# A change to a kernel

A Trainium2 kernel in raw Bass for eight cores. Each change is traced through the code before it is run; then its result is given, and at the end why.

## The inputs

From the reference program:

~~~python
D_MODEL = 2048
BATCH = 4
SEQ = 2048
DEPTH = 1
N_META = 16
S5_WIDTH = 1024
S5_GROUP = 16
S5_GROUPS = S5_WIDTH // S5_GROUP
S5_STATE = 64
N_DIR = 2
CONV_WIDTH = 1024
CONV_K = 3
FFN_HIDDEN = ((math.ceil(8 * D_MODEL / 3) + 255) // 256) * 256
IN_COLS = S5_WIDTH + 3 * CONV_WIDTH + 2 * D_MODEL
RMS_EPS = 1e-6
DT_MIN = 1e-3
DT_MAX = 1e-1
LAM_RE_MAX = -1e-4
kernel_name = 'hybrid_s5_shortconv_gated_encoder_block'
def setup_inputs(seed: int = 0) -> dict:
    key = jax.random.key(seed)
    ks = jax.random.split(key, 32)
    f32 = jnp.float32
    G, P, Q = S5_GROUPS, S5_STATE, S5_GROUP
    def nrm(k, shape, scale):
        return jax.random.normal(k, shape, f32) * scale
    x = nrm(ks[0], (BATCH, SEQ, D_MODEL), 1.0)
    meta = nrm(ks[1], (N_META, D_MODEL), 1.0)
    g_mix_pre = 1.0 + nrm(ks[2], (DEPTH, D_MODEL), 0.02)
    g_mix_post = 1.0 + nrm(ks[3], (DEPTH, D_MODEL), 0.02)
    g_ffn_pre = 1.0 + nrm(ks[4], (DEPTH, D_MODEL), 0.02)
    g_ffn_post = 1.0 + nrm(ks[5], (DEPTH, D_MODEL), 0.02)
    w_in = nrm(ks[6], (DEPTH, D_MODEL, IN_COLS), D_MODEL ** -0.5)
    gate_b = nrm(ks[7], (DEPTH, 2 * D_MODEL), 0.01)
    n_idx = jnp.arange(P, dtype=f32)
    lam_re = -0.5 + nrm(ks[8], (DEPTH, N_DIR, G, P), 0.01)
    lam_im = math.pi * n_idx + nrm(ks[9], (DEPTH, N_DIR, G, P), 0.01)
    log_dt = jax.random.uniform(ks[10], (DEPTH, N_DIR, G), f32,
                                math.log(DT_MIN), math.log(DT_MAX))
    b_re = nrm(ks[11], (DEPTH, N_DIR, G, P, Q), (2.0 * Q) ** -0.5)
    b_im = nrm(ks[12], (DEPTH, N_DIR, G, P, Q), (2.0 * Q) ** -0.5)
    c_re = nrm(ks[13], (DEPTH, N_DIR, G, Q, P), (2.0 * P) ** -0.5)
    c_im = nrm(ks[14], (DEPTH, N_DIR, G, Q, P), (2.0 * P) ** -0.5)
    d_skip = nrm(ks[15], (DEPTH, S5_WIDTH), 1.0)
    w_glu = nrm(ks[16], (DEPTH, S5_WIDTH, S5_WIDTH), S5_WIDTH ** -0.5)
    b_glu = nrm(ks[17], (DEPTH, S5_WIDTH), 0.01)
    w_s_up = nrm(ks[18], (DEPTH, S5_WIDTH, D_MODEL), S5_WIDTH ** -0.5)
    conv_w = nrm(ks[19], (DEPTH, CONV_K, CONV_WIDTH), CONV_K ** -0.5)
    conv_b = nrm(ks[20], (DEPTH, CONV_WIDTH), 0.01)
    w_c_up = nrm(ks[21], (DEPTH, CONV_WIDTH, D_MODEL), CONV_WIDTH ** -0.5)
    w_o = nrm(ks[22], (DEPTH, D_MODEL, D_MODEL), D_MODEL ** -0.5)
    w_ffn_in = nrm(ks[23], (DEPTH, D_MODEL, 2 * FFN_HIDDEN), D_MODEL ** -0.5)
    w_ffn_out = nrm(ks[24], (DEPTH, FFN_HIDDEN, D_MODEL), FFN_HIDDEN ** -0.5)
    return {'x': x, 'meta': meta, 'g_mix_pre': g_mix_pre, 'g_mix_post': g_mix_post,
            'g_ffn_pre': g_ffn_pre, 'g_ffn_post': g_ffn_post, 'w_in': w_in, 'gate_b': gate_b,
            'lam_re': lam_re, 'lam_im': lam_im, 'log_dt': log_dt, 'b_re': b_re, 'b_im': b_im,
            'c_re': c_re, 'c_im': c_im, 'd_skip': d_skip, 'w_glu': w_glu, 'b_glu': b_glu,
            'w_s_up': w_s_up, 'conv_w': conv_w, 'conv_b': conv_b, 'w_c_up': w_c_up,
            'w_o': w_o, 'w_ffn_in': w_ffn_in, 'w_ffn_out': w_ffn_out}
~~~

## The kernel

This version passes the check below. Parts that the changes do not touch are left out, as marked.

~~~python
import math
from contextlib import ExitStack
import numpy as np
import ml_dtypes
import concourse.bass as bass
import concourse.mybir as mybir
from concourse.ap import AP
from concourse.bass_utils import run_bass_kernel_spmd
F32 = mybir.dt.float32
BF16 = mybir.dt.bfloat16
I32 = mybir.dt.int32
ALU = mybir.AluOpType
AF = mybir.ActivationFunctionType
D = 2048
NTOK = 1024
NROW = 2080
NCH = 260
FFN = 5632
NFC = FFN // 128
TWO_PI = 2.0 * math.pi
SIN_S = 1.0 - 1e-5
NCORES = 8
# ... lines 23 to 28 stand in the diff
class Op:
    def __init__(self, idx, eng, fns, cost, deps, prio, dma, slot, table, lag):
        self.idx, self.eng, self.fns, self.cost, self.deps = idx, eng, fns, cost, deps
        self.prio, self.dma, self.slot, self.table, self.lag = prio, dma, slot, table, lag
        self.is_output = False
class Sched:
    ENG = ("pe", "act", "dve", "pool", "sp")
# ... lines 36 to 38 left out
    def __init__(self, nc, stack):
        self.nc, self.stack = nc, stack
        self.eng = {"pe": nc.tensor, "act": nc.scalar, "dve": nc.vector, "pool": nc.gpsimd, "sp": nc.sync}
        self.ops = []
        self.last_w, self.readers, self.seen = {}, {}, set()
        self.inherit, self.touch, self.tiles = {}, {}, []
        self.stream = "A"
        self.sub = None
    def tile(self, name, shape, dtype, addr):
        nbytes = int(np.prod(shape[1:])) * (2 if dtype == BF16 else 4)
# ... lines 49 to 71 stand in the diff
            if k in self.last_w:
                deps.add(self.last_w[k])
            if isinstance(k, tuple) and k[0] == "ps":
                for r in self.readers.get(k, ()):
# ... lines 76 to 91 stand in the diff
        n = len(self.ops)
        users = [[] for _ in range(n)]
        left = [0] * n
        for o in self.ops:
            left[o.idx] = len(o.deps)
            for d in o.deps:
                users[d].append(o.idx)
# ... lines 99 to 106 left out
        table = None
        out = []
        self.start_at = at
        while len(out) < n:
# ... lines 111 to 121 left out
            cost = o.cost
# ... lines 123 to 142 left out
    def emit(self):
# ... lines 144 to 149 left out
        def wait(e, src, val):
# ... lines 151 to 157 left out
            self.eng[e].wait_ge(sem[src] if src in cnt else dsem[src], val)
        for i in seq:
            o = self.ops[i]
            need = {}
            for d in o.deps:
                src, val = where[d]
                if need.get(src, 0) < val:
                    need[src] = val
            for src, val in sorted(need.items()):
                wait(o.eng, src, val)
            if o.dma is not None:
                if o.slot not in dsem:
                    dsem[o.slot] = self.stack.enter_context(self.nc.semaphore("d_" + o.slot))
                    dcnt[o.slot] = 0
                dcnt[o.slot] += 16
                o.fns[0](self.eng[o.eng]).then_inc(dsem[o.slot], 16)
                where[i] = (o.slot, dcnt[o.slot])
            else:
                for f in o.fns:
                    ins = f(self.eng[o.eng])
                cnt[o.eng] += 1
                ins.then_inc(sem[o.eng], 1)
                where[i] = (o.eng, cnt[o.eng])
        for o in self.ops:
# ... lines 182 to 199 stand in the diff
        kw = {} if accum is None else {"accum_out": accum}
        if func == AF.Copy and isinstance(scale, float) and scale == 1.0:
            fn = lambda e: e.copy(out=out, in_=in_)
        elif isinstance(bias, float) and bias == 0.0:
            fn = lambda e: e.activation(out=out, in_=in_, func=func, scale=scale, **kw)
        else:
            fn = lambda e: e.activation(out=out, in_=in_, func=func, bias=bias, scale=scale, **kw)
        self.add("act", [fn], cost, reads, writes, table=TABLE_SET.get(func))
    def tt(self, out, a, b, op, n, reads, writes, f=1.0):
        self.add("dve", [lambda e: e.tensor_tensor(out=out, in0=a, in1=b, op=op)], (n * f + 151) / 960.0, reads, writes)
    def stt(self, out, in0, scalar, in1, op0, op1, n, reads, writes):
        self.add("dve", [lambda e: e.scalar_tensor_tensor(out=out, in0=in0, scalar=scalar, in1=in1, op0=op0, op1=op1)],
                 (n + 151) / 960.0, reads, writes)
    def ts(self, out, in0, s1, s2, op0, op1, n, reads, writes, f=0.5):
# ... lines 214 to 221 left out
    def copy(self, out, in_, n, reads, writes, f=1.0):
# ... lines 223 to 232 left out
        S = Sched(nc, stack)
# ... lines 234 to 237 left out
def _program(nc, S):
    def din(name, shape, dt=F32):
        return nc.dram_tensor(name, list(shape), dt, kind="ExternalInput").ap()
    def scratch(name, shape, dt):
        return nc.dram_tensor(name, list(shape), dt, kind="Internal").ap()
    xseq = din("xseq", [NROW, D])
    lam_d = din("lam", [128, 192])
    pB_d = din("pB", [8, 128, 512])
    vecs_d = din("vecs", [128, 136])
    cf_d = din("cf", [128, 1412])
    cb_d = din("cb", [128, 448], BF16)
    gains_d = din("gains", [4, 128, D])
    w_in = din("w_in", [64, 128, 16 * 128])
    w_glu = din("w_glu", [128, 8 * 1024])
    w_s_up = din("w_s_up", [16, 128, 8 * 128])
    w_c_up = din("w_c_up", [16, 128, 8 * 128])
    w_o = din("w_o", [4, 128, 16 * 512])
# ... lines 255 to 263 stand in the diff
    rr = {"s": 0, "d": 0, "all": 0}
    def bank(p):
        i = pools[p][rr[p] % len(pools[p])]
        rr[p] += 1
        return ps[i], ("ps", i)
    def flat(ap):
        n = len(ap.ap) - 1
        names = "abcdef"[:n]
        return ap.rearrange("p " + " ".join(names) + " -> p (" + " ".join(names) + ")")
    cb = S.tile("cb", [128, 448], BF16, 0)
    kpos = S.tile("kpos", [128, 260], F32, 896)
    vecs = S.tile("vecs", [128, 136], F32, 1952)
    hb = S.tile("hb", [128, 40], F32, 2496)
# ... lines 277 to 280 left out
    V_GB, V_BGLU, V_CW, V_CB, V_DSK = 0, 32, 40, 64, 72
    hT = S.tile("hT", [128, 16, 1026], BF16, 3072)
    XIN = [S.tile("xin%d" % i, [128, D], F32, 35904 + 8192 * i) for i in range(3)]
    gpre = S.tile("gpre", [128, D], F32, 60480)
    XS = [S.tile("xs%d" % i, [128, D], BF16, 68672 + 4096 * i) for i in range(2)]
    wus = S.tile("wus", [128, 8, 16, 128], BF16, 76864)
    hTf = S.tile("hTf", [128, 16, 512], BF16, 109632)
# ... lines 288 to 294 stand in the diff
        slot = "xin%d" % (i % 3)
        if kind == "edge":
            S.dma("sp", xb[0:16, :], xseq[0:16, :], 131072, slot, writes=[key + (0,)])
            S.dma("sp", xb[16:32, :], xseq[NROW - 16:NROW, :], 131072, slot, writes=[key + (1,)])
# ... lines 299 to 310 stand in the diff
        kind, t = tiles[i]
        P = 32 if kind == "edge" else 128
        xb, xk = XIN[i % 3], [("xin%d" % (i % 3), 0), ("xin%d" % (i % 3), 1)]
        xs, sk = XS[i % 2], ("xs%d" % (i % 2),)
        sc, ck = small[0:P, i:i + 1], ("small", i)
        S.act(xs[0:P, :], xb[0:P, :], AF.Square, D, xk, [sk, ck], accum=sc)
        S.act(sc, sc, AF.Sqrt, 1, [ck], [ck], bias=1e-6, scale=1.0 / D)
        S.recip(sc, sc, [ck], [ck])
        S.stt(xs[0:P, :], xb[0:P, :], sc, gpre[0:P, :], ALU.mult, ALU.mult, D, xk + [ck, "gpre"], [sk])
    def trans(i):
        kind, t = tiles[i]
        xs, sk = XS[i % 2], ("xs%d" % (i % 2),)
        if kind == "edge":
            pb, pk = bank("d")
# ... lines 325 to 330 left out
        for h in range(2):
            pb, pk = bank("d")
# ... lines 333 to 335 left out
            src = pv.rearrange("p (a b) -> p a b", a=8)
            if kind == "own":
                dst, dk = hT[:, 8 * h:8 * h + 8, 128 * t:128 * t + 128], ("hT", t)
            else:
                dst, dk = hTf[:, 8 * h:8 * h + 8, 128 * (t % 4):128 * (t % 4) + 128], ("hTf", t % 4)
            if h == 0:
                S.act(dst, src, AF.Copy, 1024, [pk], [dk + (h,)])
            else:
# ... lines 344 to 361 stand in the diff
        S.copy(dst, src, 128, ["uedge"], [("ubuf", m, 2) for m in range(8)])
    norm(0)
    for i in range(len(tiles)):
        if i + 1 < len(tiles):
            norm(i + 1)
# ... lines 367 to 398 stand in the diff
    (s_lr, s_dt, s_ldt, s_th, s_zr, s_zi, s_den, s_t1, s_t2, s_t3, s_rho, s_phi) = range(12)
    def sv(i):
        return sm[:, i, :]
    def sk(i):
        return ("sm", i)
    NT = 18 * 64
    def range_reduce(r, x, q, n, keys):
        rk, xk, qk = keys
# ... lines 407 to 420 left out
    S.act(SS, T1, AF.Sin, NT, [K_[4]], [K_[2]], scale=SIN_S)
# ... lines 422 to 451 left out
    S.tt(m8(WI), t1v, t2v, ALU.add, 512, [K_[4], K_[5]], [("wtab", 1)])
    S.act(sv(s_rho), EE[:, 1024:1088], AF.Copy, 64, [K_[1]], [sk(s_rho)])
    S.ts(sv(s_t1), sv(s_th), 8.0, 2 * TWO_PI, ALU.mult, ALU.add, 64, [sk(s_th)], [sk(s_t1)])
    range_reduce(sv(s_phi), sv(s_t1), qi[:, 0:64], 64, (sk(s_phi), sk(s_t1), "qi"))
# ... lines 456 to 467 stand in the diff
        cc = lambda i: mk(pB[:, i, :], [[16, 8], [0, 8], [1, 16]])
        aa = lambda v: mk(v, [[1, 8], [64, 8], [0, 16]], off=8 * b)
        v4 = lambda v: v.rearrange("p (a b c) -> p a b c", a=8, b=8)
        ta, tb = PT[:, 0, :], PT[:, 1, :]
        ka, kb = ("ptmp", 0), ("ptmp", 1)
        w0, w1 = ("wtab", 0), ("wtab", 1)
        m1 = lambda i: flat(M1[p][:, i, :, :])
# ... lines 475 to 488 left out
    def prep2(b):
# ... lines 490 to 492 left out
        for d in range(2):
            bs = [bank("s") for _ in range(2)]
            items = []
# ... lines 496 to 503 left out
            for hh in range(2):
                mkey = ("Mst%d" % p, d, hh)
                dst = Mst[p][:, d, hh, :, :]
# ... lines 507 to 509 left out
            items = []
            for gq in range(4):
                n = 4 * d + gq
                for ri in range(2):
                    for hh in range(2):
                        r0, r1 = 64 * hh, 64 * hh + 64
                        items.append((bs[hh][0][:, 128 * gq + 64 * ri:128 * gq + 64 * ri + 64], Wt[r0:r1, ri, n, :],
                                      I2b[r0:r1, :], True, True, 64))
# ... lines 518 to 541 stand in the diff
        n0 = b * 8 + d * 4
        for gq in range(4):
            S.act(tA[:, gq * NP:(gq + 1) * NP], kpos[:, 0:NP], AF.Copy, NP, ["kpos", sk(s_phi)], [("trA", gq)], scale=sm[:, s_phi, n0 + gq:n0 + gq + 1])
        TK = [("trA", gq) for gq in range(4)]
        S.ts(tB[:, 0:W], tA[:, 0:W], 1.0 / TWO_PI, None, ALU.mult, None, W, TK, ["trB"])
        S.stt(tA[:, 0:W], tB[:, 0:W], -TWO_PI, tA[:, 0:W], ALU.mult, ALU.add, W, TK + ["trB"], TK)
        S.act(SN[d][:, W:2 * W], tA[:, 0:W], AF.Sin, W, TK, [("SN%d" % d, 1)], scale=SIN_S)
# ... lines 549 to 555 left out
    def scan_stage(b, d):
        p = b % 2
        NP = NPOS[d]
        W = 4 * NP
        n0 = b * 8 + d * 4
        for gq in range(4):
            bs = [bank("s") for _ in range(2)]
            items = []
# ... lines 564 to 569 left out
            for ri in range(2):
                S.act(Xt[:, ri * W + gq * NP:ri * W + (gq + 1) * NP], bs[ri][0][:, 0:NP], AF.Copy, NP, [bs[ri][1], sk(s_rho)], [("Xt", ri, gq)],
                      scale=sm[:, s_rho, n0 + gq:n0 + gq + 1])
# ... lines 573 to 584 left out
        cs = mk(CO[d][:], [[0, 2], [NP, 4], [1, 128]], off=k0)
# ... lines 586 to 591 left out
    def out_stage(b):
        p = b % 2
        for g8 in range(8):
# ... lines 595 to 597 left out
        items = []
# ... lines 599 to 616 left out
        go, gk = GO[b % 2], "go%d" % (b % 2)
        S.act(flat(go[:]), flat(yt[:]), AF.Gelu_apprx_tanh, 1024, [("yt", 0), ("yt", 1)], [gk])
        S.dma("sp", g_d[b], flat(go[:]), 262144, gk, reads=[gk], writes=[("g_d", b)])
    S.sub = 0
    prep1(0)
    prep2(0)
    S.sub = 9
# ... lines 624 to 626 left out
    for b in range(8):
        S.sub = 10 * (b + 1)
# ... lines 629 to 635 left out
        if b + 2 < 8:
            S.sub = 10 * (b + 1) + 15
            prep1(b + 2)
            prep2(b + 2)
# ... lines 640 to 648 stand in the diff
        ring[0] += 1
        S.dma("pool", flat(WR_[i][:, 0:k, :]), src, k * 65536, "wr%d" % i, writes=[("wr%d" % i,)])
        return WR_[i], ("wr%d" % i,)
    HT = [("hT", t, h) for t in range(8) for h in range(2)]
    HALO = [("hT", 8), ("hT", 9)]
# ... lines 654 to 661 stand in the diff
            for (lo, hi) in S3:
                pb, pk = bank("d")
                S.mms([(pb[:, 0:hi - lo], wb[:, k, :], hT[:, k, lo:hi], k == 0, k == 15, hi - lo) for k in range(16)],
                      [wk] + HT + HALO, [pk])
                for (a, z, c) in xmap(lo, hi):
                    src, dst, n = pb[:, a - lo:z - lo], xcs[:, c:c + z - a], z - a
                    key = ("xcs", lo, a)
                    if s == 0:
                        S.act(dst, src, AF.Copy, n, [pk], [key])
# ... lines 671 to 682 stand in the diff
            S.mms([(pb[:, 0:512], wb[:, k, :], hT[:, k, cs], k == 0, k == 15, 512) for k in range(16)], [wk] + HT, [pk])
            S.tt(cv[:, j, cs], pb[:], vv[:, cs], ALU.mult, 512, [pk, "vv"], [("cv", j, blk)])
    CV = [[("cv", j, blk) for j in range(8)] for blk in range(2)]
    TC = [S.tile("tc%d" % i, [128, 512], F32, 48192 + 2048 * i) for i in range(2)]
    YS = [S.tile("ys%d" % i, [128, 512], F32, 52352 + 2048 * i) for i in range(2)]
    for m in range(16):
        wc, wck = wload(w_c_up[m], 8)
        wg, wgk = wload(w_in[48 + m])
        for blk in range(2):
            cs = slice(512 * blk, 512 * blk + 512)
            pc, pck = bank("d")
            S.mms([(pc[:], wc[:, k, :], cv[:, k, cs], k == 0, k == 7, 512) for k in range(8)], [wck] + CV[blk], [pck])
            pg, pgk = bank("d")
# ... lines 696 to 717 stand in the diff
            pb, pk = bank("all")
            S.mms([(pb[:], wgl[:, k, 128 * m:128 * m + 128], gT2[:, k, 512 * blk:512 * blk + 512], k == 0, k == 7, 512) for k in range(8)],
# ... lines 720 to 745 stand in the diff
        for kq in range(4):
            S.dma("pool", flat(wo[:, nb, 4 * kq:4 * kq + 4, :]), w_o[nb][:, 2048 * kq:2048 * kq + 2048], 1048576, "wo%d" % nb,
                  reads=[("mgd", max(0, 4 * nb + kq - 2), 0)], writes=[("wo", nb, kq)])
    gpost = S.tile("gpost", [128, D], F32, 162880)
    gfpre = S.tile("gfpre", [128, D], F32, 171072)
    S.dma("sp", gpost[:], gains_d[1], 1048576, "gpost", writes=["gpost"])
# ... lines 752 to 754 left out
    XG = [S.tile("xg%d" % i, [128, D], BF16, 203840 + 4096 * i) for i in range(2)]
# ... lines 756 to 759 left out
        S.act(dst, src, AF.Sqrt, 1, srck, [dk], bias=bias, scale=1.0 / D)
        S.recip(dst, dst, [dk], [dk])
    for t in range(8):
        os_, ok = OS[t % 2], "os%d" % (t % 2)
        xg, xk = XG[t % 2], ("xg%d" % (t % 2),)
        S.dma("sp", xr[:], xseq[16 + 128 * t:144 + 128 * t, :], 1048576, "xr", writes=["xr"])
        for nb in range(4):
            pb, pk = bank("all")
# ... lines 768 to 776 left out
        S.stt(os_[:], os_[:], r1, xr[:], ALU.mult, ALU.add, D, OK + [r1k, "xr"], OK)
        S.dma("sp", hs_d[128 * t:128 * t + 128, :], os_[:], 1048576, ok, reads=OK, writes=[("hs_d", t)])
        S.act(xg[:], os_[:], AF.Square, D, OK, [xk, r2k], accum=r2)
        rnorm(r2, r2k, r2, [r2k], 1e-6)
        S.stt(xg[:], os_[:], r2, gfpre[:], ALU.mult, ALU.mult, D, OK + [r2k, "gfpre"], [xk])
        for h in range(2):
# ... lines 783 to 789 stand in the diff
                S.act(dst, src, AF.Copy, 1024, [pk], [("hN", t, h)])
            else:
                S.copy(dst, src, 1024, [pk], [("hN", t, h)], f=0.5)
    WF = [S.tile("wf%d" % i, [128, 16, 128], BF16, 35904 + 4096 * i) for i in range(5)]
    SG = [S.tile("sgt%d" % i, [128, 512], F32, 56384 + 2048 * i) for i in range(4)]
    agr = S.tile("agr", [128, NFC, NTOK], BF16, 64576)
# ... lines 796 to 802 left out
    for mi in range(NFC):
        wg, wgk = fload(w_fi[mi])
        wu, wuk = fload(w_fi[NFC + mi])
        for blk in range(2):
            cs = slice(512 * blk, 512 * blk + 512)
            pg, pgk = bank("all")
            S.mms([(pg[:], wg[:, k, :], hN[:, k, cs], k == 0, k == 15, 512) for k in range(16)], [wgk] + HN[blk], [pgk])
            pu, puk = bank("all")
            S.mms([(pu[:], wu[:, k, :], hN[:, k, cs], k == 0, k == 15, 512) for k in range(16)], [wuk] + HN[blk], [puk])
            ti = (2 * mi + blk) % 4
# ... lines 813 to 832 stand in the diff
    for nb in range(4):
        for kc in range(4):
            S.dma("pool", flat(WFO[kc][:]), w_fo[4 * kc + nb], 11 * 262144, "wfo%d" % kc,
                  reads=[("agr", 14 + 6 * kc, 0)] if nb == 0 else [], writes=[("wfo%d" % kc,)])
            if nb == 3:
                continue
            if kc == 0:
                bs = [(ps[t], ("ps", t)) for t in range(8)]
            for t in range(8):
# ... lines 842 to 849 stand in the diff
        evac(t, 3, pb, pk)
# ... lines 851 to 862 stand in the diff
    cb = np.zeros((128, 448), np.float32)
    cb[:, 0:128] = np.eye(128)
    cb[:, 128:192] = np.concatenate([np.eye(64), np.eye(64)], 0)
    cb[:, 192:320] = (jj >= ii)
    cb[:, 320:448] = (ii >= jj)
    expo = np.zeros((18, 8, 2, 4), np.float32)
# ... lines 869 to 871 left out
    expo[16], expo[17] = 8, 1
    cf = np.concatenate([expo.reshape(-1), np.arange(NCH, dtype=np.float32)])
    return np.ascontiguousarray(np.broadcast_to(cf[None, :], (128, 1412))), cb.astype(ml_dtypes.bfloat16)
def _blocks(w, n):
    k, c = w.shape[0] // 128, w.shape[1] // n
    return np.ascontiguousarray(np.asarray(w).reshape(k, 128, c, n).transpose(2, 1, 0, 3)).reshape(c, 128, k * n)
def _core_inputs(inp, b, half, shared):
# ... lines 879 to 889 stand in the diff
    src = [np.asarray(inp[k])[0] for k in ("lam_re", "lam_im", "log_dt", "b_re", "b_im", "c_re", "c_im")]
    for d in range(2):
        o = od[d]
# ... lines 893 to 904 left out
    vecs = np.zeros((128, 136), np.float32)
# ... lines 906 to 913 left out
    vecs[:, 72:136] = np.tile(np.asarray(inp["d_skip"][0]).reshape(64, 16).T, (8, 1))
# ... lines 915 to 918 left out
def kernel(**inputs):
    inp = {k: np.asarray(v) for k, v in inputs.items()}
    cf, cb = _consts()
    gains = np.stack([np.broadcast_to(inp[k][0][None, :], (128, D)) for k in ("g_mix_pre", "g_mix_post", "g_ffn_pre", "g_ffn_post")]).astype(np.float32)
    shared = {
# ... lines 924 to 927 left out
        "w_ffn_out": np.concatenate([_blocks(inp["w_ffn_out"][0][1408 * i:1408 * i + 1408], 512) for i in range(4)], 0),
    }
    in_maps = [_core_inputs(inp, c // 2, c % 2, shared) for c in range(NCORES)]
    if "nc" not in _NC_CACHE:
        _NC_CACHE["nc"] = build_nc()
    nc = _NC_CACHE["nc"]
# ... lines 934 to 940 stand in the diff
            out[c // 2, 1024:] = o[::-1]
    return out
~~~

## The check

Each version is built for the chip and then run in the instruction-level simulator with its race detector on. The run must end, and the outputs must be finite and agree with the reference within bounds. A version can fail by a data race, a semaphore race, a deadlock, NaN or inf, wrong values, a read of memory that it has not written, or a refusal by the build. The simulator fills memory that was never written with NaN and refuses most reads of bytes that still belong to an earlier tile.

## Change 1, to the kernel above

~~~diff
--- before.py
+++ after.py
@@ -23,6 +23,7 @@
 LO = 16512
 HI = 229376
 NPOS = (130, 258)
+EARLY = (1, 3, 5, 7, 9, 11)
 TABLE_SET = {AF.Sqrt: "sqrt", AF.Exp: "exp", AF.Gelu_apprx_tanh: "gelu", AF.Sin: "silu", AF.Tanh: "silu", AF.Silu: "silu"}
 def mk(v, dims, off=0):
     return AP(v.tensor, v.offset + off, [list(v.ap[0])] + [list(d) for d in dims])
@@ -49,23 +50,19 @@
         lo, hi = addr, addr + nbytes
         assert LO + hi <= HI, ("SBUF overflow", name, hi)
         assert name not in self.touch, name
-        inh = set()
-        for (n, a, b) in self.tiles:
-            if a < hi and lo < b:
-                inh |= self.touch[n]
-                inh |= self.inherit[n]
-        self.inherit[name] = inh
+        self.inherit[name] = [n for (n, a, b) in self.tiles if a < hi and lo < b]
         self.touch[name] = set()
         self.tiles.append((name, lo, hi))
         return self.nc.alloc_sbuf_tensor_at(name, list(shape), dtype, offset=LO + addr)
-    def add(self, eng, fns, cost, reads, writes, dma=None, slot=None, table=None, lag=0.0):
+    def add(self, eng, fns, cost, reads, writes, dma=None, slot=None, table=None, lag=0.0, early=0):
         idx = len(self.ops)
         deps = set()
         for k in list(reads) + list(writes):
             tn = k[0] if isinstance(k, tuple) else k
             if k not in self.seen:
                 self.seen.add(k)
-                deps |= self.inherit.get(tn, set())
+                for n in self.inherit.get(tn, ()):
+                    deps |= self.touch[n]
             if tn in self.touch:
                 self.touch[tn].add(idx)
         for k in reads:
@@ -76,16 +73,17 @@
                     if self.ops[r].eng != eng:
                         deps.add(r)
         for k in writes:
-            if k in self.last_w:
+            rd = self.readers.get(k, ())
+            deps.update(rd)
+            if k in self.last_w and not rd:
                 deps.add(self.last_w[k])
-            deps.update(self.readers.get(k, ()))
         for k in reads:
             self.readers.setdefault(k, []).append(idx)
         for k in writes:
             self.last_w[k] = idx
             self.readers[k] = []
         base = self.BASE_D[eng] if self.stream == "D" else self.BASE[self.stream]
-        prio = (base + self.sub if self.sub is not None else base, idx)
+        prio = ((base + self.sub if self.sub is not None else base) - early, idx)
         self.ops.append(Op(idx, eng, fns, cost, deps, prio, dma, slot, table, lag))
         return self.ops[-1]
     def order(self):
@@ -182,18 +180,18 @@
             if o.is_output:
                 wait("sp", o.slot, 16)
         self.n_sems = len(dsem) + len(cnt)
-    def dma(self, q, out, in_, nbytes, slot, reads=(), writes=(), is_output=False):
-        o = self.add(q, [lambda e: e.dma_start(out=out, in_=in_)], 1.0 if q == "pool" else 0.1, reads, writes, dma=nbytes, slot=slot)
+    def dma(self, q, out, in_, nbytes, slot, reads=(), writes=(), is_output=False, lag=0.0):
+        o = self.add(q, [lambda e: e.dma_start(out=out, in_=in_)], 1.0 if q == "pool" else 0.4, reads, writes, dma=nbytes, slot=slot, lag=lag)
         o.is_output = is_output
     def mms(self, items, reads, writes, lag=0.0):
         def one(o, l, r, st, sp):
             return lambda e: e.matmul(o, lhsT=l, rhs=r, start=st, stop=sp)
         fns = [one(*it[:5]) for it in items]
         self.add("pe", fns, sum(max(0.06, it[5] / 2400.0 + 0.0025) for it in items), reads, writes, lag=lag)
-    def transposes(self, items, reads, writes):
+    def transposes(self, items, reads, writes, early=100000):
         def one(o, i, idn):
             return lambda e: e.transpose(out=o, in_=i, identity=idn)
-        self.add("pe", [one(*it) for it in items], 0.08 * len(items), reads, writes)
+        self.add("pe", [one(*it) for it in items], 0.08 * len(items), reads, writes, early=early)
     def act(self, out, in_, func, n, reads, writes, bias=0.0, scale=1.0, accum=None):
         ap = (not isinstance(bias, float)) + (not isinstance(scale, float))
         cost = 0.19 + 0.09 * ap + n / 1200.0 + (0.19 if accum is not None else 0.0)
@@ -255,9 +253,10 @@
     w_fi = din("w_ffn_in", [88, 128, 16 * 128])
     w_fo = din("w_ffn_out", [16, 128, 11 * 512])
     out_d = nc.dram_tensor("out", [NTOK, D], F32, kind="ExternalOutput").ap()
-    u_d = scratch("u_d", [8, 128, 8 * NCH], BF16)
+    u_d = scratch("u_d", [2, 8, 128, 8 * 130], BF16)
     g_d = scratch("g_d", [8, 128, 8 * 128], BF16)
     yc_d = scratch("yc_d", [16, 128, NTOK], F32)
+    gs_d = scratch("gs_d", [16, 128, NTOK], F32)
     hs_d = scratch("hs_d", [NTOK, D], F32)
     ps = [nc.alloc_psum_tensor("ps%d" % i, [128, 512], F32) for i in range(8)]
     pools = {"s": [0, 1, 2, 3], "d": [4, 5, 6, 7], "all": list(range(8))}
@@ -288,7 +287,7 @@
     ubuf = S.tile("ubuf", [128, 8, 8, 130], BF16, 126016)
     uedge = S.tile("uedge", [128, 8, 32], BF16, 142656)
     hTe = S.tile("hTe", [128, 16, 32], BF16, 143168)
-    tiles = [("own", t) for t in range(8)] + [("edge", 0)] + [("far", t) for t in range(8)]
+    tiles = [("own", t) for t in range(4)] + [("edge", 0)] + [("own", t) for t in range(4, 8)] + [("far", t) for t in range(8)]
     def load_x(i):
         kind, t = tiles[i]
         xb, key = XIN[i % 3], ("xin%d" % (i % 3),)
@@ -299,12 +298,17 @@
         else:
             r0 = 16 + 128 * t + (1024 if kind == "far" else 0)
             S.dma("sp", xb[:], xseq[r0:r0 + 128, :], 1048576, slot, writes=[key + (0,), key + (1,)])
+    expo = S.tile("expo", [128, 18 * 64], F32, 159808)
+    lam = S.tile("lam_s", [128, 192], F32, 207552)
     for i in range(3):
         load_x(i)
         if i == 0:
             S.dma("sp", cb[:], cb_d, 114688, "cb", writes=["cb"])
             S.dma("sp", gpre[:], gains_d[0], 1048576, "gpre", writes=["gpre"])
+            S.dma("sp", lam[:], lam_d, 98304, "lam", writes=["lam_s"])
+            S.dma("sp", expo[:], cf_d[:, 0:1152], 589824, "expo", writes=["expo"])
             S.dma("sp", vecs[:], vecs_d, 69632, "vecs", writes=["vecs"])
+            S.dma("sp", kpos[:], cf_d[:, 1152:1412], 133120, "kpos", writes=["kpos"])
     for m in range(8):
         S.dma("pool", flat(wus[:, m, :, :]), w_in[m], 1048576, "wus%d" % m, writes=[("wus", m)])
     def norm(i):
@@ -344,18 +348,19 @@
                 S.copy(dst, src, 1024, [pk], [dk + (h,)], f=0.5)
         if kind == "far" and t == 0:
             S.copy(hT[:, :, 1025:1026], hTf[:, :, 0:1], 16, [("hTf", 0, 0), ("hTf", 0, 1)], [("hT", 9)])
-    def uproj(src, keys, blk, off):
+    def uproj(src, keys, blk, far):
+        off = 0 if far else 2
         for m in range(8):
             pb, pk = bank("d")
             S.mms([(pb[:, 0:512], wus[:, m, k, :], src[:, k, :], k == 0, k == 15, 512) for k in range(16)],
                   [("wus", m)] + keys, [pk])
-            S.act(mk(ubuf[:, m, :, :], [[130, 8], [1, 64]], off=off + 64 * blk), mk(pb[:], [[1, 8], [8, 64]]), AF.Copy, 512,
+            S.act(ubuf[:, m, 4 * blk:4 * blk + 4, off:off + 128], pb[:].rearrange("p (j n) -> p j n", j=4), AF.Copy, 512,
                   [pk], [("ubuf", m, blk)])
-    def uout(far):
-        for m in range(8):
-            dst = u_d[m].rearrange("p (j n) -> p j n", j=8)[:, :, 130 * far:130 * far + 130]
-            S.dma("sp", dst, ubuf[:, m, :, :], 266240, "uo%d" % (m % 4), reads=[("ubuf", m, 0), ("ubuf", m, 1), ("ubuf", m, 2)],
-                  writes=[("u_d", m, far)])
+            if blk == 1:
+                uout(m, far)
+    def uout(m, far):
+        S.dma("act", u_d[far, m], flat(ubuf[:, m, :, :]), 266240, "uo%d" % (m % 4), reads=[("ubuf", m, 0), ("ubuf", m, 1), ("ubuf", m, 2)],
+              writes=[("u_d", m, far)])
     def uedge_copy(far):
         src = mk(uedge[:], [[32, 8], [1, 8], [8, 2]], off=16 * far)
         dst = mk(ubuf[:], [[1040, 8], [130, 8], [1, 2]], off=128 * far)
@@ -367,32 +372,26 @@
         if i + 3 < len(tiles):
             load_x(i + 3)
         trans(i)
-        if i in (3, 7):
-            blk = i // 4
-            uproj(hT[:, :, 512 * blk:512 * blk + 512], [("hT", t, h) for t in range(4 * blk, 4 * blk + 4) for h in range(2)], blk, 2)
-        if i == 8:
+        if i in (3, 8):
+            blk = 0 if i == 3 else 1
+            uproj(hT[:, :, 512 * blk:512 * blk + 512], [("hT", t, h) for t in range(4 * blk, 4 * blk + 4) for h in range(2)], blk, 0)
+        if i == 4:
             pb, pk = bank("d")
             for m in range(8):
                 S.mms([(pb[:, 32 * m:32 * m + 32], wus[:, m, k, :], hTe[:, k, :], k == 0, k == 15, 32) for k in range(16)],
                       [("wus", m), "hTe"], [pk])
             S.copy(flat(uedge[:]), pb[:, 0:256], 256, [pk], ["uedge"])
             uedge_copy(0)
-            uout(0)
+        if i == 8:
             uedge_copy(1)
         if i in (12, 16):
-            uproj(hTf[:, :, :], [("hTf", t, h) for t in range(4) for h in range(2)], (i - 12) // 4, 0)
-    uout(1)
+            uproj(hTf[:, :, :], [("hTf", t, h) for t in range(4) for h in range(2)], (i - 12) // 4, 1)
     S.stream = "S"
     tbK = S.tile("tbK", [128, 2, 18 * 64], F32, 146496)
     wtab = S.tile("wtab", [128, 2, 8 * 64], F32, 155712)
-    expo = S.tile("expo", [128, 18 * 64], F32, 159808)
-    sm = S.tile("sm", [128, 16, 64], F32, 172096)
-    TT = [S.tile("tt%d" % i, [128, 18 * 64], F32, 176192 + 4608 * i) for i in range(6)]
-    qi = S.tile("qi", [128, 18 * 64], I32, 176192 + 4608 * 6)
-    lam = S.tile("lam_s", [128, 192], F32, 211072)
-    S.dma("sp", lam[:], lam_d, 98304, "lam", writes=["lam_s"])
-    S.dma("sp", expo[:], cf_d[:, 0:1152], 589824, "expo", writes=["expo"])
-    S.dma("sp", kpos[:], cf_d[:, 1152:1412], 133120, "kpos", writes=["kpos"])
+    sm = S.tile("sm", [128, 16, 64], F32, 208320)
+    TT = [S.tile("tt%d" % i, [128, 18 * 64], F32, 172672 + 4608 * i) for i in range(6)]
+    qi = S.tile("qi", [128, 18 * 64], I32, 172672 + 4608 * 6)
     halfpi = small[:, 63:64]
     S.memset(halfpi, math.pi / 2, [], [("small", 63)])
     LRE, LIM, LDT = lam[:, 0:64], lam[:, 64:128], lam[:, 128:192]
@@ -456,12 +455,12 @@
     S.ts(hb[:], vecs[:, 0:40], 0.5, None, ALU.mult, None, 40, ["vecs"], ["hb"])
     PT = S.tile("ptmp", [128, 2, 1024], F32, 159808)
     Wt = S.tile("Wt", [128, 2, 8, 128], BF16, 168000)
-    M1 = [S.tile("M1_%d" % i, [128, 2, 8, 128], BF16, 176192 + 4096 * i) for i in range(2)]
-    Mst = [S.tile("Mst%d" % i, [128, 2, 2, 4, 128], BF16, 184384 + 4096 * i) for i in range(2)]
-    Vst = [S.tile("Vst%d" % i, [128, 2, 2, 4, 128], BF16, 192576 + 4096 * i) for i in range(2)]
-    tA = S.tile("trA", [128, 1032], F32, 200768)
-    tB = S.tile("trB", [128, 1032], I32, 204896)
-    pB = S.tile("pB", [128, 4, 128], F32, 209024)
+    M1 = [S.tile("M1_%d" % i, [128, 2, 8, 128], BF16, 172672 + 4096 * i) for i in range(2)]
+    Mst = [S.tile("Mst%d" % i, [128, 2, 2, 4, 128], BF16, 180864 + 4096 * i) for i in range(2)]
+    Vst = [S.tile("Vst%d" % i, [128, 2, 2, 4, 128], BF16, 189056 + 4096 * i) for i in range(2)]
+    tA = S.tile("trA", [128, 1032], F32, 197248)
+    tB = S.tile("trB", [128, 1032], I32, 201376)
+    pB = S.tile("pB", [128, 4, 128], F32, 205504)
     def prep1(b):
         p = b % 2
         S.dma("sp", flat(pB[:]), pB_d[b], 262144, "pB", writes=["pB"])
@@ -518,24 +517,25 @@
             S.mms(items, WK + ["cb"], [bs[0][1], bs[1][1]])
             for hh in range(2):
                 S.act(flat(Vst[p][:, d, hh, :, :]), bs[hh][0][:], AF.Copy, 512, [bs[hh][1]], [("Vst%d" % p, d, hh)])
-    UB = [S.tile("Ub%d" % i, [128, 8, NCH], BF16, 56448 + 4160 * i) for i in range(2)]
-    Xt = S.tile("Xt", [128, 2064], F32, 81152)
-    Pt = S.tile("Pt", [128, 2064], F32, 81152 + 8256)
-    Qt = S.tile("Qt", [128, 2064], F32, 81152 + 16512)
-    CO = [S.tile("CO0", [128, 520], F32, 105920), S.tile("CO1", [128, 1032], F32, 108000)]
-    SN = [S.tile("SN0", [128, 1040], F32, 112128), S.tile("SN1", [128, 2064], F32, 116288)]
-    RH = [S.tile("RH0", [128, 520], F32, 124544), S.tile("RH1", [128, 1032], F32, 126624)]
-    Gt = S.tile("Gt", [128, 2, 2, 4, 128], BF16, 130752)
-    yt = S.tile("yt", [128, 8, 128], F32, 134848)
-    GO = [S.tile("go%d" % i, [128, 8, 128], BF16, 138944 + 2048 * i) for i in range(2)]
+    UB = [S.tile("Ub%d" % i, [128, 8, NCH], BF16, 57408 + 4160 * i) for i in range(2)]
+    Xt = S.tile("Xt", [128, 2064], F32, 82112)
+    Pt = S.tile("Pt", [128, 2064], F32, 82112 + 8256)
+    Qt = S.tile("Qt", [128, 2064], F32, 82112 + 16512)
+    CO = [S.tile("CO0", [128, 520], F32, 106880), S.tile("CO1", [128, 1032], F32, 108960)]
+    SN = [S.tile("SN0", [128, 1040], F32, 113088), S.tile("SN1", [128, 2064], F32, 117248)]
+    RH = [S.tile("RH0", [128, 520], F32, 125504), S.tile("RH1", [128, 1032], F32, 127584)]
+    Gt = S.tile("Gt", [128, 2, 2, 4, 128], BF16, 131712)
+    yt = S.tile("yt", [128, 8, 128], F32, 135808)
+    GO = [S.tile("go%d" % i, [128, 8, 128], BF16, 139904 + 2048 * i) for i in range(2)]
     def load_u(b):
         ub = UB[b % 2]
-        for j in range(8):
-            src = u_d[b].rearrange("(g c) (j n) -> j c g n", g=8, j=8)[j]
-            S.dma("sp", ub[16 * j:16 * j + 16, :, :], src, 66560, "ub%d" % (b % 2), reads=[("u_d", b, 0), ("u_d", b, 1)],
-                  writes=[("Ub%d" % (b % 2), j)])
+        for far in range(2):
+            for j in range(8):
+                src = u_d[far, b].rearrange("(g c) (j n) -> j c g n", g=8, j=8)[j]
+                S.dma("sp", ub[16 * j:16 * j + 16, :, 130 * far:130 * far + 130], src, 33280, "ub%d%d" % (far, b % 2), reads=[("u_d", b, far)],
+                      writes=[("Ub%d" % (b % 2), j, far)])
     def ukeys(b):
-        return [("Ub%d" % (b % 2), j) for j in range(8)]
+        return [("Ub%d" % (b % 2), j, far) for j in range(8) for far in range(2)]
     def trig(b, d):
         NP = NPOS[d]
         W = 4 * NP
@@ -640,9 +640,9 @@
     S.sub = None
     S.stream = "D"
     WR_ = [S.tile("wr%d" % i, [128, 16, 128], BF16, 35904 + 4096 * i) for i in range(3)]
-    xcs = S.tile("xcs", [128, 1026], F32, 48192)
-    vv = S.tile("vv", [128, NTOK], F32, 52352)
-    cv = S.tile("cv", [128, 8, NTOK], BF16, 64768)
+    xcs = S.tile("xcs", [128, 1280], F32, 48192)
+    vv = S.tile("vv", [128, NTOK], F32, 53312)
+    cv = S.tile("cv", [128, 8, NTOK], BF16, 65728)
     ring = [0]
     def wload(src, k=16):
         i = ring[0] % 3
@@ -654,8 +654,8 @@
     S3 = [(0, 342), (342, 684), (684, 1026)]
     def xmap(lo, hi):
         if hi <= 1024:
-            return [(lo, hi, lo + 1)]
-        return [(lo, 1024, lo + 1), (1024, 1025, 0), (1025, 1026, 1025)]
+            return [(lo, hi, lo + 128)]
+        return [(lo, 1024, lo + 128), (1024, 1025, 0), (1025, 1026, 1279)]
     for j in range(8):
         for s in (0, 2):
             wb, wk = wload(w_in[8 + 8 * s + j])
@@ -671,12 +671,15 @@
                     else:
                         S.tt(dst, dst, src, ALU.mult, n, [pk, key], [key])
         ZK = [("xcs", lo, a) for (lo, hi) in S3 for (a, z, c) in xmap(lo, hi)]
+        S.act(xcs[:, 1:128], xcs[:, 1024:1151], AF.Copy, 127, ZK, [("xcs", "lo")])
+        S.act(xcs[:, 1152:1279], xcs[:, 129:256], AF.Copy, 127, ZK, [("xcs", "hi")])
+        ZK += [("xcs", "lo"), ("xcs", "hi")]
         w0, w1, w2 = [vecs[:, V_CW + 8 * q + j:V_CW + 8 * q + j + 1] for q in range(3)]
         cbias = vecs[:, V_CB + j:V_CB + j + 1]
         wb, wk = wload(w_in[16 + j])
-        S.act(vv[:], xcs[:, 1:1025], AF.Identity, NTOK, ZK + ["vecs"], ["vv"], bias=cbias, scale=w1)
+        S.act(vv[:], xcs[:, 128:1152], AF.Identity, NTOK, ZK + ["vecs"], ["vv"], bias=cbias, scale=w1)
         S.stt(vv[:], xcs[:, 0:1024], w0, vv[:], ALU.mult, ALU.add, NTOK, ZK + ["vv", "vecs"], ["vv"])
-        S.stt(vv[:], xcs[:, 2:1026], w2, vv[:], ALU.mult, ALU.add, NTOK, ZK + ["vv", "vecs"], ["vv"])
+        S.stt(vv[:], xcs[:, 256:1280], w2, vv[:], ALU.mult, ALU.add, NTOK, ZK + ["vv", "vecs"], ["vv"])
         for blk in range(2):
             cs = slice(512 * blk, 512 * blk + 512)
             pb, pk = bank("d")
@@ -696,22 +699,31 @@
             S.mms([(pg[:], wg[:, k, :], hT[:, k, cs], k == 0, k == 15, 512) for k in range(16)], [wgk] + HT, [pgk])
             S.act(TC[blk][:], pg[:], AF.Tanh, 512, [pgk, "hb"], ["tc%d" % blk], bias=hb[:, 16 + m:17 + m], scale=0.5)
             S.stt(YS[blk][:], TC[blk][:], 1.0, pc[:], ALU.add, ALU.mult, 512, ["tc%d" % blk, pck], ["ys%d" % blk])
-            S.dma("sp", yc_d[m][:, cs], YS[blk][:], 262144, "ys%d" % blk, reads=["ys%d" % blk], writes=[("yc_d", m, blk)])
+            S.dma("sp", yc_d[m][:, cs], YS[blk][:], 262144, "ys%d" % blk, reads=["ys%d" % blk], writes=[("yc_d", m, blk)], lag=4.0)
+    for m in EARLY:
+        wg, wgk = wload(w_in[32 + m])
+        for blk in range(2):
+            cs = slice(512 * blk, 512 * blk + 512)
+            pg, pgk = bank("d")
+            S.mms([(pg[:], wg[:, k, :], hT[:, k, cs], k == 0, k == 15, 512) for k in range(16)], [wgk] + HT, [pgk])
+            S.act(YS[blk][:], pg[:], AF.Tanh, 512, [pgk, "hb"], ["ys%d" % blk], bias=hb[:, m:m + 1], scale=0.5)
+            S.dma("sp", gs_d[m][:, cs], YS[blk][:], 262144, "ys%d" % blk, reads=["ys%d" % blk], writes=[("gs_d", m, blk)], lag=4.0)
     S.stream = "M"
-    wgl = S.tile("wgl", [128, 8, 1024], BF16, 146496)
+    wgl = S.tile("wgl", [128, 8, 1024], BF16, 144000)
     for kq in range(2):
         S.dma("pool", flat(wgl[:, 4 * kq:4 * kq + 4, :]), w_glu[:, 4096 * kq:4096 * kq + 4096], 2097152, "wgl%d" % kq, writes=[("wgl", kq)])
-    gT = S.tile("gT", [128, 8, 8, 128], BF16, 130112)
+    gT = S.tile("gT", [128, 8, 8, 128], BF16, 160384)
     for b in range(8):
         for g8 in range(8):
             src = g_d[b].rearrange("(i c) (g n) -> g c i n", i=8, g=8)[g8]
-            S.dma("sp", gT[16 * g8:16 * g8 + 16, b, :, :], src, 32768, "gT%d" % (b % 4), reads=[("g_d", b)], writes=[("gT", b, g8)])
+            S.dma("sp" if b < 7 or g8 % 2 else "act", gT[16 * g8:16 * g8 + 16, b, :, :], src, 32768, "gT%d" % b, reads=[("g_d", b)], writes=[("gT", b, g8)])
     GK = [("gT", b, g8) for b in range(8) for g8 in range(8)]
     g3 = S.tile("g3", [128, 8, NTOK], BF16, 179264)
     YR = [S.tile("yr%d" % i, [128, NTOK], F32, 195648 + 4096 * i) for i in range(4)]
     WM = [S.tile("wm%d" % i, [128, 24, 128], BF16, 35904 + 6144 * i) for i in range(3)]
     TS = [S.tile("tsm%d" % i, [128, 512], F32, 54336 + 2048 * i) for i in range(4)]
     mgd = S.tile("mgd", [128, 16, NTOK], BF16, 64576)
+    GS = [S.tile("gs%d" % i, [128, NTOK], F32, 162880 + 4096 * i) for i in range(2)]
     gT2 = gT[:].rearrange("p b i n -> p b (i n)")
     for m in range(8):
         for blk in range(2):
@@ -720,26 +732,35 @@
                   [("wgl", 0), ("wgl", 1)] + GK, [pk])
             ti = (2 * m + blk) % 4
             S.act(TS[ti][:], pb[:], AF.Tanh, 512, [pk, "hb"], ["tsm%d" % ti], bias=hb[:, 32 + m:33 + m], scale=0.5)
-            S.stt(mk(g3[:, m, :], [[1, 4], [8, 128]], off=4 * blk), TS[ti][:].rearrange("p (i n) -> p i n", i=4), 1.0,
-                  gT[:, m, 4 * blk:4 * blk + 4, :], ALU.add, ALU.mult, 512, ["tsm%d" % ti] + GK, [("g3", m, blk)])
+            S.stt(g3[:, m, 512 * blk:512 * blk + 512], TS[ti][:], 1.0, gT2[:, m, 512 * blk:512 * blk + 512], ALU.add, ALU.mult, 512,
+                  ["tsm%d" % ti] + GK, [("g3", m, blk)])
     G3 = [("g3", m, blk) for m in range(8) for blk in range(2)]
     for m in range(16):
         wi = m % 3
         wb, wk = WM[wi], "wm%d" % wi
         S.dma("pool", flat(wb[:, 0:8, :]), w_s_up[m], 524288, wk + "s", writes=[(wk, 0)])
-        S.dma("pool", flat(wb[:, 8:24, :]), w_in[32 + m], 1048576, wk + "g", writes=[(wk, 1)])
         yr, yk = YR[m % 4], ("yr%d" % (m % 4),)
+        if m in EARLY:
+            gi = EARLY.index(m) % 2
+            gs, gk = GS[gi], ("gs%d" % gi,)
+            S.dma("sp", gs[:], gs_d[m], 524288, "gs%d" % gi, reads=[("gs_d", m, 0), ("gs_d", m, 1)], writes=[gk])
+        else:
+            S.dma("pool", flat(wb[:, 8:24, :]), w_in[32 + m], 1048576, wk + "g", writes=[(wk, 1)])
         S.dma("sp", yr[:], yc_d[m], 524288, "yr%d" % (m % 4), reads=[("yc_d", m, 0), ("yc_d", m, 1)], writes=[yk])
         for blk in range(2):
             cs = slice(512 * blk, 512 * blk + 512)
-            pg, pgk = bank("all")
-            S.mms([(pg[:], wb[:, 8 + k, :], hT[:, k, cs], k == 0, k == 15, 512) for k in range(16)], [(wk, 1)] + HT, [pgk])
+            ti = (2 * m + blk) % 4
+            t, tk = TS[ti], "tsm%d" % ti
+            if m in EARLY:
+                src, sk_ = gs[:, cs], gk
+            else:
+                pg, pgk = bank("all")
+                S.mms([(pg[:], wb[:, 8 + k, :], hT[:, k, cs], k == 0, k == 15, 512) for k in range(16)], [(wk, 1)] + HT, [pgk])
+                S.act(t[:], pg[:], AF.Tanh, 512, [pgk, "hb"], [tk], bias=hb[:, m:m + 1], scale=0.5)
+                src, sk_ = t[:], tk
             pc, pck = bank("all")
             S.mms([(pc[:], wb[:, k, :], g3[:, k, cs], k == 0, k == 7, 512) for k in range(8)], [(wk, 0)] + G3, [pck])
-            ti = (2 * m + blk) % 4
-            t, tk = TS[ti], "tsm%d" % ti
-            S.act(t[:], pg[:], AF.Tanh, 512, [pgk, "hb"], [tk], bias=hb[:, m:m + 1], scale=0.5)
-            S.stt(t[:], t[:], 1.0, pc[:], ALU.add, ALU.mult, 512, [tk, pck], [tk])
+            S.stt(t[:], src, 1.0, pc[:], ALU.add, ALU.mult, 512, [sk_, pck], [tk])
             S.stt(mgd[:, m, cs], t[:], 0.5, yr[:, cs], ALU.mult, ALU.add, 512, [tk, yk], [("mgd", m, blk)])
     wo = S.tile("wo", [128, 4, 16, 512], BF16, 97344)
     for nb in range(4):
@@ -783,7 +804,7 @@
             pb, pk = bank("all")
             pv = pb[:].bitcast(BF16)
             S.transposes([(pv[:, k * 128:(k + 1) * 128], xg[:, (8 * h + k) * 128:(8 * h + k + 1) * 128], identb) for k in range(8)],
-                         [xk, "cb"], [pk])
+                         [xk, "cb"], [pk], early=0)
             src = pv.rearrange("p (a b) -> p a b", a=8)
             dst = hN[:, 8 * h:8 * h + 8, 128 * t:128 * t + 128]
             if h == 0:
@@ -813,20 +834,22 @@
             S.act(SG[ti][:], pg[:], AF.Silu, 512, [pgk], ["sgt%d" % ti])
             S.tt(agr[:, mi, cs], pu[:], SG[ti][:], ALU.mult, 512, [puk, "sgt%d" % ti], [("agr", mi, blk)])
     WFO = [S.tile("wfo%d" % i, [128, 11, 512], BF16, 154688 + 11264 * i) for i in range(4)]
-    gp2 = S.tile("gp2", [128, D], F32, 199744)
-    S.dma("sp", gp2[:], gains_d[3], 1048576, "gp2", writes=["gp2"])
+    gp2a = S.tile("gp2a", [128, 1536], F32, 199744)
+    gp2b = S.tile("gp2b", [128, 512], F32, 205888)
+    S.dma("sp", gp2a[:], gains_d[3][:, 0:1536], 786432, "gp2a", writes=["gp2a"])
+    S.dma("sp", gp2b[:], gains_d[3][:, 1536:2048], 262144, "gp2b", writes=["gp2b"])
     facc = S.tile("facc", [128, 8, 1536], F32, 3072)
-    hs = S.tile("hs", [128, D], F32, 52224)
+    HSA = [S.tile("hsa0", [128, 1536], F32, 52224), None]
+    HSB = [S.tile("hsb0", [128, 512], F32, 58368), S.tile("hsb1", [128, 512], F32, 209280)]
     STG = [S.tile("stg%d" % i, [128, 512], F32, 60416 + 2048 * i) for i in range(2)]
     fs = S.tile("fs", [128, 48], F32, 208000)
     sqj = S.tile("sqj", [128, 512], BF16, 208256)
     def evac(t, nb, pb, pk):
         S.act(sqj[:], pb[:], AF.Square, 512, [pk], ["sqj", ("fs", t, nb)], accum=fs[:, 4 * t + nb:4 * t + nb + 1])
         if nb < 3:
-            dst, dk = facc[:, t, 512 * nb:512 * nb + 512], ("facc", t, nb)
+            S.tt(facc[:, t, 512 * nb:512 * nb + 512], pb[:], gp2a[:, 512 * nb:512 * nb + 512], ALU.mult, 512, [pk, "gp2a"], [("facc", t, nb)])
         else:
-            dst, dk = STG[t % 2][:], "stg%d" % (t % 2)
-        S.tt(dst, pb[:], gp2[:, 512 * nb:512 * nb + 512], ALU.mult, 512, [pk, "gp2"], [dk])
+            S.tt(STG[t % 2][:], pb[:], gp2b[:], ALU.mult, 512, [pk, "gp2b"], ["stg%d" % (t % 2)])
     def fomm(t, kc, pb, pk):
         S.mms([(pb[:], agr[:, 11 * kc + k, 128 * t:128 * t + 128], WFO[kc][:, k, :], kc == 0 and k == 0, kc == 3 and k == 10, 512)
                for k in range(11)], [("wfo%d" % kc,)] + [("agr", 11 * kc + k, t // 4) for k in range(11)], [pk])
@@ -842,8 +865,15 @@
                 fomm(t, kc, *bs[t])
                 if kc == 3:
                     evac(t, nb, *bs[t])
+    HSA[1] = S.tile("hsa1", [128, 1536], F32, 199744)
+    def load_h(t):
+        i = t % 2
+        S.dma("sp", HSA[i][:], hs_d[128 * t:128 * t + 128, 0:1536], 786432, "hsa%d" % i, reads=[("hs_d", t)], writes=["hsa%d" % i])
+        S.dma("sp", HSB[i][:], hs_d[128 * t:128 * t + 128, 1536:2048], 262144, "hsb%d" % i, reads=[("hs_d", t)], writes=["hsb%d" % i])
+    load_h(0)
+    load_h(1)
     for t in range(8):
-        S.dma("sp", hs[:], hs_d[128 * t:128 * t + 128, :], 1048576, "hs", reads=[("hs_d", t)], writes=["hs"])
+        i = t % 2
         pb, pk = ps[t], ("ps", t)
         for kc in range(4):
             fomm(t, kc, pb, pk)
@@ -851,12 +881,17 @@
         r, rk = fs[:, 32 + t:33 + t], ("fs", 32 + t)
         S.rsum(r, fs[:, 4 * t:4 * t + 4], [("fs", t, nb) for nb in range(4)], [rk])
         rnorm(r, rk, r, [rk], 1e-6)
-        sgk, st = "stg%d" % (t % 2), STG[t % 2]
-        FK = [("facc", t, nb) for nb in range(3)]
-        S.stt(facc[:, t, :], facc[:, t, :], r, hs[:, 0:1536], ALU.mult, ALU.add, 1536, FK + [rk, "hs"], FK)
-        S.dma("sp", out_d[128 * t:128 * t + 128, 0:1536], facc[:, t, :], 786432, "out0", reads=FK, is_output=True)
-        S.stt(st[:], st[:], r, hs[:, 1536:2048], ALU.mult, ALU.add, 512, [sgk, rk, "hs"], [sgk])
-        S.dma("sp", out_d[128 * t:128 * t + 128, 1536:2048], st[:], 262144, "out1", reads=[sgk], is_output=True)
+        rows = slice(128 * t, 128 * t + 128)
+        for c in range(3 if t == 7 else 1):
+            lo, hi = (512 * c, 512 * c + 512) if t == 7 else (0, 1536)
+            FK = [("facc", t, nb) for nb in range(lo // 512, hi // 512)]
+            S.stt(facc[:, t, lo:hi], facc[:, t, lo:hi], r, HSA[i][:, lo:hi], ALU.mult, ALU.add, hi - lo, FK + [rk, "hsa%d" % i], FK)
+            S.dma("act" if c == 1 else "sp", out_d[rows, lo:hi], facc[:, t, lo:hi], 512 * (hi - lo), "out%d" % c, reads=FK, is_output=True)
+        sgk, st = "stg%d" % i, STG[i]
+        S.stt(st[:], st[:], r, HSB[i][:], ALU.mult, ALU.add, 512, [sgk, rk, "hsb%d" % i], [sgk])
+        S.dma("act" if t == 7 else "sp", out_d[rows, 1536:2048], st[:], 262144, "outb%d" % i, reads=[sgk], is_output=True)
+        if t + 2 < 8:
+            load_h(t + 2)
 def _consts():
     r = np.arange(128)
     ii, jj = r[:, None] // 16, r[None, :] // 16
@@ -879,11 +914,12 @@
     x = np.asarray(inp["x"])[b]
     meta = np.asarray(inp["meta"])
     z16 = np.zeros((16, D), np.float32)
+    perm = lambda r: r.reshape(128, 8, D).transpose(1, 0, 2).reshape(1024, D)
     if half == 0:
-        xseq = np.concatenate([meta, x[:1024], x[1024:], z16], 0)
+        xseq = np.concatenate([meta, perm(x[:1024]), perm(x[1024:]), z16], 0)
         od = (0, 1)
     else:
-        xseq = np.concatenate([z16, x[1024:][::-1], x[:1024][::-1], meta[::-1]], 0)
+        xseq = np.concatenate([z16, perm(x[1024:][::-1]), perm(x[:1024][::-1]), meta[::-1]], 0)
         od = (1, 0)
     lam = np.zeros((128, 3, 8, 2, 4), np.float32)
     pB = np.zeros((8, 128, 4, 2, 4, 16), np.float32)
@@ -934,7 +970,7 @@
     res = run_bass_kernel_spmd(nc, in_maps, core_ids=list(range(NCORES)))
     out = np.zeros((4, 2048, D), np.float32)
     for c in range(NCORES):
-        o = np.asarray(res.results[c]["out"])
+        o = np.asarray(res.results[c]["out"]).reshape(8, 128, D).transpose(1, 0, 2).reshape(NTOK, D)
         if c % 2 == 0:
             out[c // 2, :1024] = o
         else:
~~~

### Trace

1. Hunks in order.
- `EARLY` is new.
- `tile` stores overlapping names and `add` unions their `touch` sets at first key use. `add` drops the last-writer edge when readers exist, and `early` shifts priority.
- `dma` gains `lag` and a 0.4 cost; transposes gain early=100000.
- `u_d` becomes [2,8,128,1040]; `gs_d` is new.
- The tile list is reordered; `expo`, `lam_s` and `kpos` load early.
- `uproj`/`uout`: one output per m, issued on act, slots `uo0..3`.
- `sm`, TT, M1 to pB and Ub to GO move.
- `load_u` is split by far, slots `ub{far}{parity}`.
- `xcs` has 1280 columns with two wrap copies; early gates go through YS to `gs_d`.
- `wgl` and `gT` move, with slots `gT0..7`; g3 is unpermuted; `GS` is new.
- gp2 and hs are split, the tail outputs are split, and host tokens are permuted.

2. Does lazy inheritance lose an old user? Names are taken from earlier tiles, and touches at first use. `GS` (162880..171072) lies over `gT` (160384..176768) and is declared before gT's reads are added. Its first DMA is added after the whole GLU loop, so `touch["gT"]` is complete. HSA[1] (199744..205888) covers gp2a. Its first load is added after the nb<3 evacuations, and nb=3 reads gp2b. Both close.

3. Does dropping `last_w` lose an edge? Each reader since that write took the RAW edge. An in-place operation clears its own entry through `self.readers[k] = []`. Writer, reader, new writer stays a chain.

4. Addresses.
- vv ends at 57408, where Ub starts; Ub ends at 65728, where cv starts; cv ends at 82112, where Xt starts.
- Qt ends 106880, CO 113088, SN 125504, RH 131712, Gt 135808, yt 139904, GO 144000; wgl ends 160384.
- M1 ends 180864, Mst 189056, Vst 197248, tA 201376, tB 205504, pB 207552, lam 208320, sm 212416. The limit is 229376-16512=212864, so 448 bytes remain.
- In the tail, gp2b ends 207936, fs starts 208000, sqj ends 209280, hsb1 ends 211328.

No live pair overlaps without inheritance.

5. Is the permutation consistent? Host row 128j+n holds token 8n+j. `uproj` block 0 writes j=0..3 and block 1 writes j=4..7, with offset 2 near and 0 far. The edge copy fills the other two columns. In the convolution, the left neighbour of (0,n) is (7,n-1). `xcs[:,1:128]` takes 1024..1150, which is (7,0..126). The right wrap 1152..1278 takes 129..255, which is (0,1..127). Slots 0 and 1279 hold the halos. The host output transpose inverts the map, so values agree.

6. Are u keys written before use? Near tiles are i=0..3 and 5..8, with the edge at i=4. `("ubuf",m,2)` is written at i=4 and the near `uout(m,0)` follows block 1 at i=8. `uedge_copy(1)` writes all eight keys and so waits for all eight near outputs. Far outputs read key 2, so every near increment has completed before any far output issues. Far blocks run at i=12 and i=16.

7. Semaphores of the far outputs. At i=16, m=0 issues `S.dma("act", u_d[far, m], ... "uo%d" % (m % 4)`. Slot uo0 had 32 from near m=0 and m=4. Far m=0 raises it to 48 and far m=4 to 64. Does any wait sit between them on another engine? `load_u(0)` issues on sp and reads `("u_d", 0, 1)`, whose recorded value is ("uo0", 48).

8. Is `load_u(0)` held until far m=4 has issued? Ub0 is 57408..61568 and overlaps xin2 and gpre. Their last users are the norms, added before `trans(16)` and the last `uproj`. Each m takes 16 matmuls of 0.216 us, about 3.5 us, so m=4 comes about 14 us after m=0. A DMA's fixed cost is about 2 us. No printed dependency holds `load_u(0)` past that window, so the list order can place its wait at 48 ahead of far m=4.

9. Is far m=4's increment ordered after that sp wait? Its dependencies are the `ubuf` keys of m=4, written by act and the edge copy. None leads back to sp's load. Before the change the outputs and `load_u` were both on sp, so a later uo0 increment followed the wait in program order. Now the issuer is act. The Trainium skill's page on DMA says that completion is not FIFO per issuing engine and that two in-flight DMAs sharing a semaphore can satisfy a wait before the first has landed. Lines 151-157, which may adjust wait values, are left out. Raising a value to the count issued so far would not cover a DMA emitted later on act. The question stays open against the code.

10. Other shared slots. Both `ub` slots are waited for in full by consumers of `ukeys`, and reloads follow those readers. `gT7` mixes sp and act, but all GK readers need the total of 128. The ys stores that feed `yr` and `gs` are issued and waited for on sp. `outb1` changes to act at t=7, after the DVE write waited for the earlier STG1 output. These close.

11. Early gates: `hb` columns 0..15 and `w_in[32+m]` match the non-early branch. For m=1, `GS[0]` is loaded after both `gs_d` halves, and m=5 reloads it after the readers of `gs0`. An unwritten `(wk,1)` is never read on those trips. The transposes' priority changes only the choice among ready operations, so no cycle arises.

12. Weighing: data ordering, values and space close. The exposed place is uo0..uo3, where an sp wait for far m can be met partly by the act-issued DMA of far m+4. It depends on the emitted order, which the timing favours, and on left-out wait code. The forecast is a semaphore race, with moderate confidence.

Verdict before the run: it fails with a semaphore race (chance of passing: 42 in 100).

### Result

The version passed the check.

## Why change 1 passed

A near version failed with a data race:

~~~text
RaceCondition: Single-core race (core 0)
READ(gT_109) without proper synchronization with prior op WRITE(gs0_123) that updates d_gs0 to 16, but this READ only waited on d_gs0 >= 0. The prior op is SDMA packets on HWDGE queue of SP (qSPDynamicHW) engines 0,1,2,3,4,5,6,7,8,9,10,11,12,13,14,15 (#276 on engine 0).
Prior Instruction I-7271 :  SP DMACopy out=[dt.float32@gs0_123_set:[[1024, 128], [1, 1024]]] in=[dt.float32@gs_d_set+131072:[[1024, 128], [1, 1024]]] queue=qSPDynamicHW mode=Copy oob_is_err=True cce_op=AluOpType.bypass single_packet=False ant_dge_precooked=True  update:S[d_gs0]+=16
[cut]
~~~

From that version to this one (the hunks that bear on the fault; 3 others are left out):

~~~diff
--- before.py
+++ after.py
@@ -51,14 +51,9 @@
         assert LO + hi <= HI, ("SBUF overflow", name, hi)
         assert name not in self.touch, name
-        inh = set()
-        for (n, a, b) in self.tiles:
-            if a < hi and lo < b:
-                inh |= self.touch[n]
-                inh |= self.inherit[n]
-        self.inherit[name] = inh
+        self.inherit[name] = [n for (n, a, b) in self.tiles if a < hi and lo < b]
         self.touch[name] = set()
         self.tiles.append((name, lo, hi))
         return self.nc.alloc_sbuf_tensor_at(name, list(shape), dtype, offset=LO + addr)
-    def add(self, eng, fns, cost, reads, writes, dma=None, slot=None, table=None, lag=0.0):
+    def add(self, eng, fns, cost, reads, writes, dma=None, slot=None, table=None, lag=0.0, early=0):
         idx = len(self.ops)
         deps = set()
@@ -88,5 +84,5 @@
             self.readers[k] = []
         base = self.BASE_D[eng] if self.stream == "D" else self.BASE[self.stream]
-        prio = (base + self.sub if self.sub is not None else base, idx)
+        prio = ((base + self.sub if self.sub is not None else base) - early, idx)
         self.ops.append(Op(idx, eng, fns, cost, deps, prio, dma, slot, table, lag))
         return self.ops[-1]
~~~

The riskiest place is `GS`, at 162880..171072, inside `gT`, at 160384..176768. `GS` is declared after the `gT` load DMAs are added, but before the GLU loop adds the matmuls and `S.stt` calls that read `gT`.

The near version computed `inh |= self.touch[n]` inside `tile`. That set held the `gT` loads and none of those later reads. Its message fits: READ(gT_109) races with WRITE(gs0_123). The source offset 131072 is 128*1024 elements, so the write is the first gate load, m=1. It names the DMA writer; the reader is likely a GLU matmul or `S.stt`.

This version stores only overlapping names and, as the diff of Change 1 shows, runs `for n in self.inherit.get(tn, ()): deps |= self.touch[n]` when a key is first used. The first `gs0` DMA is added after the whole GLU loop, so it depends on all `gT` readers. Dropping the recursive union loses nothing, because `self.tiles` lists every earlier tile and each direct overlap is found.

The rule comes from the code: a tile placed over another must wait for all users added before its own first use, not only before its declaration. The `early` hunks change priority and add no edge. The original kernel had the eager form but no `GS`.

The trace in hindsight. Step 2 closed the deciding place correctly. The slot counts of step 7 are right. The error is the weight that step 12 gave to the possibility raised in steps 8 and 9. Step 8 says "the list order can place its wait at 48 ahead of far m=4"; no emitted order was derived, yet the possibility became the forecast.

Step 9 also says a later uo0 increment formerly "followed the wait in program order". That holds only for an increment emitted after the wait. The old `uout` loop added all far outputs, m=0 and m=4 both on `"uo%d" % (m % 4)`, before `load_u`. The move to act alone was not shown to create an overlap.

Step 8's own figures, about 14 us between the two outputs against about 2 us of fixed DMA cost, argued against one. They are timing and not an ordering, so they do not prove safety either. The checker reported no race here; whether a chip run could meet one is not run. That concern deserved less weight than the fully traced `GS` edge.

To carry over. When a tile is declared over an older tile whose reads are added later, check whether the helper collects the older tile's users at declaration or at the new tile's first use.
